# A change to a kernel

A Trainium2 kernel in Tile for eight cores. Each change is traced through the code before it is run; then its result is given, and at the end why.

## The inputs

From the reference program:

~~~python
D_MODEL = 1024
BATCH = 1
SEQ = 256
DEPTH = 1
CHUNK = 64
NORM_EPS = 1e-5
SB_HEADS = 8
SB_HEAD_DIM = 64
SB_WIDTH = SB_HEADS * SB_HEAD_DIM
Q_BLOCK = 128
POOL_WINDOWS = (2, 4, 8, 16)
POOL_GROUPS = len(POOL_WINDOWS)
POOL_GROUP_DIM = 128
POOL_WIDTH = POOL_GROUPS * POOL_GROUP_DIM
MIX_WIDTH = SB_WIDTH + POOL_WIDTH
IN_PROJ_WIDTH = 3 * SB_WIDTH + POOL_WIDTH
N_EXPERTS = 32
TOP_K = 4
D_FF = D_MODEL
SWIGLU_LIMIT = 7.0
SWIGLU_ALPHA = 1.702
EXPERT_BLOCK = 256
kernel_name = "stickbreak_pool_hybrid_moe"
_drawn_inputs = setup_float32
def setup_float32(seed: int = 0) -> dict:
    key = jax.random.key(0)
    ks = jax.random.split(key, 17)
    f32 = jnp.float32
    nrm = lambda k, shape, s: jax.random.normal(k, shape, f32) * s
    L = DEPTH
    return {
        "x": jax.random.normal(ks[0], (BATCH, SEQ, D_MODEL), f32),
        "norm1_g": 1.0 + nrm(ks[1], (L, D_MODEL), 0.02),
        "w_in": nrm(ks[2], (L, D_MODEL, IN_PROJ_WIDTH), D_MODEL ** -0.5),
        "sb_norm_g": 1.0 + nrm(ks[3], (L, SB_WIDTH), 0.02),
        "w_pool": nrm(ks[4], (L, POOL_GROUPS, POOL_GROUP_DIM, POOL_GROUP_DIM), POOL_GROUP_DIM ** -0.5),
        "pool_scale": 1.0 + nrm(ks[5], (L, POOL_GROUPS, POOL_GROUP_DIM), 0.02),
        "w_out": nrm(ks[6], (L, MIX_WIDTH, D_MODEL), MIX_WIDTH ** -0.5),
        "norm2_g": 1.0 + nrm(ks[7], (L, D_MODEL), 0.02),
        "w_router": nrm(ks[8], (L, D_MODEL, N_EXPERTS), D_MODEL ** -0.5),
        "b_router": nrm(ks[9], (L, N_EXPERTS), 0.01),
        "w_gate_up": nrm(ks[10], (L, N_EXPERTS, D_MODEL, 2 * D_FF), D_MODEL ** -0.5),
        "b_gate_up": nrm(ks[11], (L, N_EXPERTS, 2 * D_FF), 0.02),
        "w_down": nrm(ks[12], (L, N_EXPERTS, D_FF, D_MODEL), D_FF ** -0.5),
        "b_down": nrm(ks[13], (L, N_EXPERTS, D_MODEL), 0.02),
        "final_norm_g": 1.0 + nrm(ks[14], (D_MODEL,), 0.02),
    }
def setup_float32(seed=0):
    import zlib
    import numpy as np
    out = dict(_drawn_inputs(seed))
    spreads = {}
    factors = {'b_router': 2.869, 'b_gate_up': 6.653, 'b_down': 7.547, 'final_norm_g': 2.869}
    for name, (base, spread) in spreads.items():
        noise = np.random.default_rng([zlib.crc32(name.encode()), seed]).standard_normal(out[name].shape)
        drawn = base * np.exp(spread * noise) if base else spread * noise
        out[name] = __import__('jax').numpy.asarray(drawn.astype(out[name].dtype))
    for name, factor in factors.items():
        out[name] = (out[name] * factor).astype(out[name].dtype)
    return out
def setup_inputs():
    return {k: jnp.asarray(v).astype(jnp.bfloat16) for k, v in setup_float32(0).items()}
~~~

## The kernel

This version passes the check below.

~~~python
import numpy as np
import concourse.bass as bass
from concourse import mybir
BF = mybir.dt.bfloat16
F32 = mybir.dt.float32
U32 = mybir.dt.uint32
I32 = mybir.dt.int32
A = mybir.AluOpType
ACTF = mybir.ActivationFunctionType
ALL = ("core_a", "core_b", "hbm")
P = 128
CAP = 64
EPS = 1e-5
SYNC = mybir.DependencyInfo(mybir.DependencyClass.Sync, mybir.DependencyReason.DATA)
def input_shard_spec():
    return {
        "w_gate_up": (None, ALL, None, None),
        "b_gate_up": (None, ALL, None),
        "w_down": (None, ALL, None, None),
        "b_down": (None, ALL, None),
    }
def kernel(tc, ins, outs):
    nc = tc.nc
    with nc.allow_non_contiguous_dma(reason="small strided loads"):
        _body(tc, nc, ins, outs[0])
def _body(tc, nc, ins, out):
    from contextlib import ExitStack
    wtab = nc.inline_tensor(
        np.array([[2.0 ** (c // 2 + 1)] for c in range(8)], dtype=np.float32), name="wtab"
    )
    PE_, ACT_, DVE_ = mybir.EngineType.PE, mybir.EngineType.Activation, mybir.EngineType.DVE
    with ExitStack() as es:
        pers = es.enter_context(tc.sbuf_pool(name="pers", bufs=1))
        wpool = es.enter_context(tc.sbuf_pool(name="wts", bufs=3))
        es.enter_context(tc.manual_schedule(engines={PE_, ACT_, DVE_}))
        og = pers.tile([P, 2176], BF, name="og")
        recv1 = og[:].rearrange("p (c n) -> p c n", c=2)
        og8 = og[:, 0:2048].rearrange("p (a n) -> p a n", a=8)
        allh = pers.tile([P, 8, 256], BF, name="allh")
        gk = pers.tile([P, 2, 4], F32, name="gk")
        rsg = pers.tile([P, 2, 1], F32, name="rsg")
        rv = [pers.tile([P, 2, 256], BF, name=f"rv{q}") for q in range(4)]
        cc = es.enter_context(
            tc.collective(
                replica_groups=[list(range(8))],
                shared_outs=[og[:], allh[:], gk[:], rsg[:]] + [r[:] for r in rv],
                sems=9,
            )
        )
        s_rs, s_h, s_g = cc.sems[0:3]
        s_f = cc.sems[3:5]
        s_q = cc.sems[5:9]
        fs = ExitStack()
        front = fs.enter_context(tc.sbuf_pool(name="front", bufs=1))
        ps = ExitStack()
        psF = ps.enter_context(tc.psum_pool(name="psF", bufs=1))
        x_sb = front.tile([P, 2, 1024], BF, name="x_sb", tag="x4")
        gv = front.tile([8, P], BF, name="gv")
        win = front.tile([P, 8, 320], BF, name="win")
        wwin = front.tile([P, 1], F32, name="wwin")
        wo = front.tile([P, 1024], BF, name="wo")
        wr = front.tile([P, 8, 32], BF, name="wr")
        g2p = front.tile([P, 8], BF, name="g2p")
        gsb16 = front.tile([P, 2], BF, name="gsb16")
        wpl = front.tile([P, 64], BF, name="wpl")
        xq = front.tile([32, 1024], BF, name="xq")
        br = front.tile([32, 32], BF, name="br")
        gf = pers.tile([P, 256], BF, name="gf")
        g4 = front.tile([4, 2, 256], BF, name="g4")
        sel4 = front.tile([4, 4, 32], BF, name="sel4")
        bgu = pers.tile([P, 2048], BF, name="bgu")
        bdn = pers.tile([P, 1024], BF, name="bdn")
        dmy = pers.tile([1, 2], F32, name="dmy")
        nc.vector.memset(dmy[:], 0.0)
        nc.scalar.activation(dmy[:, 1:2], dmy[:, 0:1], ACTF.Sigmoid)
        nhalf = pers.tile([P, 1], F32, name="nhalf")
        nc.vector.memset(nhalf[:], -0.5)
        d0i = front.tile([P, P], I32, name="d0i", tag="d0i")
        nc.gpsimd.iota(d0i[:], pattern=[[1, P]], base=0, channel_multiplier=-1)
        dts = front.tile([P, 2, 256], F32, name="dts", tag="aT")
        nc.gpsimd.iota(dts[:], pattern=[[-128, 2], [1, 256]], base=0, channel_multiplier=-1, allow_small_or_imprecise_dtypes=True)
        tp1 = front.tile([P, 256], F32, name="tp1", tag="keep")
        nc.gpsimd.iota(tp1[:], pattern=[[1, 256]], base=1, channel_multiplier=0, allow_small_or_imprecise_dtypes=True)
        iot = pers.tile([P, 64], F32, name="iot")
        nc.gpsimd.iota(iot[:], pattern=[[1, 64]], base=0, channel_multiplier=0, allow_small_or_imprecise_dtypes=True)
        nc.gpsimd.memset(sel4[:], 1.0)
        nc.gpsimd.affine_select(
            out=sel4[:], in_=sel4[:], pattern=[[-1, 4], [0, 32]], compare_op=A.is_equal, fill=0.0, base=0, channel_multiplier=1
        )
        nc.gpsimd.memset(bgu[:], 0.0)
        nc.gpsimd.memset(bdn[:], 0.0)
        wdmas = []
        def load(dst, src):
            return tc.keep_in_program_order(nc.sync.dma_start(out=dst, in_=src))
        def wload(dst, src, ahead=3):
            d = load(dst, src)
            if len(wdmas) >= ahead:
                tc.add_manual_dep(d.ins, wdmas[-ahead].ins.name, SYNC, reason="keep the DMA queue short")
            wdmas.append(d)
        xv = ins["x"][0].rearrange("(c p) d -> p c d", p=P)
        for c in range(2):
            load(x_sb[:, c], xv[:, c])
        load(gv[:], ins["norm1_g"][0].rearrange("(k p) -> k p", p=P))
        pid_a = nc.scalar.partition_id()
        wiv = ins["w_in"][0].rearrange("(k p) n -> p k n", p=P)
        for j in range(3):
            nc.scalar.dma_start(out=win[:, :, 64 * j : 64 * j + 64], in_=wiv[:, :, bass.ds(pid_a * 64 + 512 * j, 64)])
        nc.scalar.dma_start(out=win[:, :, 192:320], in_=wiv[:, :, bass.ds((pid_a // 2) * 128 + 1536, 128)])
        pid = nc.sync.partition_id()
        grp = pid // 2
        load(wwin[:], wtab[bass.ds(pid, 1), :].to_broadcast([P, 1]))
        def late_loads():
            load(wo[0:64], ins["w_out"][0, bass.ds(pid * 64, 64), :])
            yield
            load(wo[64:128], ins["w_out"][0, bass.ds(pid * 64 + 512, 64), :])
            load(g2p[:], ins["norm2_g"][0].rearrange("(p k) -> p k", p=P))
            load(wr[:], ins["w_router"][0].rearrange("(p k) e -> p k e", p=P))
            yield
            load(
                gsb16[0:64, 0:1],
                ins["sb_norm_g"][0, bass.ds(pid * 64, 64)].rearrange("(p o) -> p o", o=1),
            )
            load(
                gsb16[64:128, 1:2],
                ins["pool_scale"][0].rearrange("g d -> (g d)")[bass.ds(pid * 64, 64)].rearrange("(p o) -> p o", o=1),
            )
            yield
            load(
                wpl[:],
                ins["w_pool"][0].rearrange("g c d -> (g c) d")[bass.ds(grp * 128, 128), bass.ds((pid % 2) * 64, 64)],
            )
            yield
            for c in range(2):
                load(xq[c * 16 : c * 16 + 16], ins["x"][0, bass.ds(pid * 32, 32), :].rearrange("(t c) n -> c t n", c=2)[c])
            yield
            load(g4[:, 0], ins["norm2_g"][0].rearrange("(q n) -> q n", q=4))
            load(g4[:, 1], ins["final_norm_g"].rearrange("(q n) -> q n", q=4))
            yield
            load(br[:], ins["b_router"][0:1, :].to_broadcast([32, 32]))
            load(bgu[0:4], ins["b_gate_up"][0])
            load(bdn[0:4], ins["b_down"][0])
        more = late_loads()
        wg, wd = [], []
        for e in range(4):
            g = wpool.tile([P, 8, 2048], BF, name="wg")
            d = wpool.tile([P, 8, 1024], BF, name="wd")
            gsrc = ins["w_gate_up"][0, e].rearrange("(k p) n -> p k n", p=P)
            dsrc = ins["w_down"][0, e].rearrange("(k p) n -> p k n", p=P)
            for i in range(8):
                if e < 3:
                    wload(g[:, i], gsrc[:, i])
                else:
                    b, j, ks = i // 4, i // 2 % 2, slice(i % 2 * 4, i % 2 * 4 + 4)
                    o = slice(j * 1024 + b * 512, j * 1024 + b * 512 + 512)
                    wload(g[:, ks, o], gsrc[:, ks, o])
                if e + i > 0:
                    next(more, None)
            for q in (0, 2, 1, 3):
                for ks in [slice(0, 8)] if e < 3 or q < 3 else [slice(0, 4), slice(4, 6), slice(6, 8)]:
                    wload(d[:, ks, q * 256 : q * 256 + 256], dsrc[:, ks, q * 256 : q * 256 + 256], 3 if ks.start < 6 else 4)
                next(more, None)
            wg.append(g)
            wd.append(d)
        def rsqrt(dst, src, scale, sbuf=False):
            eng = nc.gpsimd if sbuf else nc.vector
            eng.tensor_scalar(dst, src, scale, EPS, A.mult, A.add)
            nc.gpsimd.tensor_tensor(dst, dst, nhalf[:].to_broadcast(list(dst.shape)), A.pow)
        warm = front.tile([P, 512], BF, name="warm", tag="mpool")
        nc.vector.memset(warm[:], 0.0)
        wm_ps = psF.tile([P, 512], F32, name="wm_ps", tag="b4")
        for i in range(7):
            nc.tensor.matmul(wm_ps[:], warm[:, 0:128], warm[:], start=True, stop=True)
        d0 = front.tile([P, P], F32, name="d0", tag="d0")
        nc.vector.tensor_copy(d0[:], d0i[:])
        ident = pers.tile([P, P], BF, name="ident")
        nc.vector.tensor_scalar(ident[:], d0[:], 0.0, None, A.is_equal)
        identf = pers.tile([P, P], F32, name="identf")
        nc.vector.tensor_scalar(identf[:], d0[:], 0.0, None, A.is_equal)
        inv = front.tile([P, 384], F32, name="inv", tag="inv")
        nc.vector.memset(inv[:, 128:256], 0.0)
        nc.vector.tensor_scalar(inv[:, 0:128], d0[:], 0.0, None, A.is_ge)
        nc.vector.tensor_scalar(inv[:, 256:384], d0[:], 0.0, None, A.is_ge)
        neg = front.tile([P, 384], BF, name="neg", tag="neg")
        nc.vector.tensor_scalar(neg[:], inv[:], -1e30, None, A.mult)
        gT_ps = psF.tile([P, 8], BF, name="gT_ps", tag="b7")
        nc.tensor.transpose(gT_ps[:], gv[:], ident[0:8, 0:8])
        gT = front.tile([P, 8], F32, name="gT")
        ss1 = front.tile([P, 2], F32, name="ss1")
        rs1 = front.tile([P, 2], F32, name="rs1")
        junk = front.tile([P, 1024], BF, name="junk", tag="mpool")
        junk2 = front.tile([P, 1024], BF, name="junk2", tag="qkT")
        nc.scalar.activation(junk[:], x_sb[:, 0], ACTF.Square, accum_out=ss1[:, 0:1])
        nc.vector.scalar_tensor_tensor(
            junk2[:], x_sb[:, 1], 1.0, x_sb[:, 1], A.mult, A.mult, accum_out=ss1[:, 1:2]
        )
        nc.vector.tensor_copy(gT[:], gT_ps[:])
        rsqrt(rs1[:], ss1[:], 1.0 / 1024, True)
        hi = front.tile([P, 8, 256], BF, name="hi", tag="hi")
        lo = front.tile([P, 8, 256], BF, name="lo", tag="lo")
        xT_ps = [psF.tile([P, 2, 256], BF, name=f"xT_ps{i}", tag=f"b{i}") for i in range(4)]
        korder = (0, 2, 4, 6, 1, 3, 5, 7)
        for k in korder:
            o = xT_ps[k // 2][:, k % 2]
            for c in range(2):
                nc.tensor.transpose(o[:, c * 128 : c * 128 + 128], x_sb[:, c, k * 128 : k * 128 + 128], ident[:])
            nc.scalar.activation(hi[:, k], o, ACTF.Copy, scale=gT[:, k : k + 1])
            nc.vector.scalar_tensor_tensor(lo[:, k], o, gT[:, k : k + 1], hi[:, k], A.mult, A.subtract)
        rr_ps = psF.tile([P, 256], F32, name="rr_ps", tag="b7")
        for c in range(2):
            nc.tensor.matmul(
                rr_ps[:, c * 128 : c * 128 + 128], rs1[:, c : c + 1].to_broadcast([P, P]), identf[:], start=True, stop=True
            )
        rr = front.tile([P, 256], F32, name="rr", tag="rr")
        nc.scalar.activation(rr[:], rr_ps[:], ACTF.Copy)
        icnt = front.tile([P, 256], F32, name="icnt", tag="qkT")
        nc.vector.tensor_scalar(icnt[:], tp1[:], wwin[:], None, A.min)
        nc.vector.reciprocal(icnt[:], icnt[:])
        mpool = front.tile([P, 2, 256], F32, name="mpool", tag="mpool")
        late = front.tile([P, 1024], F32, name="late", tag="lo")
        nc.vector.tensor_scalar(mpool[:], dts[:], wwin[:], None, A.is_lt)
        nc.vector.scalar_tensor_tensor(mpool[:], dts[:], 0.0, mpool[:], A.is_ge, A.mult)
        nc.vector.tensor_tensor(mpool[:], mpool[:], icnt[:].unsqueeze(1).to_broadcast([P, 2, 256]), A.mult)
        nc.vector.scalar_tensor_tensor(mpool[:], dts[:], 0.0, mpool[:], A.is_equal, A.subtract)
        qk_ps = psF.tile([P, 256], F32, name="qk_ps", tag="b4")
        vu_ps = [psF.tile([P, 192], F32, name=f"vu_ps{c}", tag=f"b{5 + c}") for c in range(2)]
        for n, k in enumerate(korder):
            for i, xt in enumerate((hi, lo)):
                nc.tensor.matmul(qk_ps[:], win[:, k, 0:128], xt[:, k], start=n + i == 0, stop=n + i == 8)
        for c in range(2):
            for n, k in enumerate(korder):
                for i, xt in enumerate((hi, lo)):
                    nc.tensor.matmul(
                        vu_ps[c][:], xt[:, k, c * 128 : c * 128 + 128], win[:, k, 128:320], start=n + i == 0, stop=n + i == 8
                    )
        woT_ps = psF.tile([P, 8, P], BF, name="woT_ps", tag="b2")
        qkT = front.tile([64, 2, 256], F32, name="qkT", tag="qkT")
        nc.vector.tensor_tensor(qkT[:, 0], qk_ps[0:64], rr[0:64], A.mult)
        nc.vector.tensor_tensor(qkT[:, 1], qk_ps[64:128], rr[64:128], A.mult)
        vu = front.tile([P, 2, 192], F32, name="vu")
        for c in range(2):
            nc.scalar.activation(vu[:, c], vu_ps[c][:], ACTF.Copy, scale=rs1[:, c : c + 1])
        z_ps = psF.tile([P, 384], F32, name="z_ps", tag="b0")
        nc.tensor.matmul(z_ps[:], ident[:], neg[:], start=True, stop=False)
        nc.tensor.matmul(z_ps[:, 0:128], qkT[:, 0, 0:128], qkT[:, 1, 0:128], start=False, stop=False)
        nc.tensor.matmul(z_ps[:, 128:384], qkT[:, 0, 128:256], qkT[:, 1, :], start=False, stop=True)
        for k in range(8):
            nc.tensor.transpose(woT_ps[:, k], wo[:].rearrange("m (p k) -> m k p", k=8)[:, k], ident[:])
        keep = front.tile([P, 384], F32, name="keep", tag="keep")
        beta = front.tile([P, 384], F32, name="beta", tag="beta")
        nc.scalar.activation(keep[:], z_ps[:], ACTF.Sigmoid, scale=-0.125)
        nc.scalar.activation(beta[:], z_ps[:], ACTF.Sigmoid, scale=0.125)
        pk = front.tile([P, 385], F32, name="pk", tag="hi")
        nc.gpsimd.memset(pk[:, 384:385], 1.0)
        nc.vector.tensor_tensor_scan(pk[:, 383::-1], keep[:, ::-1], inv[:, ::-1], 1.0, A.mult, A.max)
        nc.vector.tensor_tensor(beta[:], beta[:], pk[:, 1:385], A.mult)
        mp_ps = psF.tile([P, 256], F32, name="mp_ps", tag="b1")
        for sc in range(2):
            nc.tensor.matmul(mp_ps[:], vu[:, sc, 64:192], mpool[:, sc], start=sc == 0, stop=sc == 1)
        g2T = front.tile([P, 8], F32, name="g2T")
        nc.scalar.activation(g2T[:], g2p[:], ACTF.Copy)
        wrf = front.tile([P, 8, 32], F32, name="wrf", tag="qkT")
        wrh = front.tile([P, 2, 8, 32], BF, name="wrh", tag="rr")
        nc.gpsimd.tensor_tensor(wrf[:], wr[:], g2T[:].unsqueeze(2).to_broadcast([P, 8, 32]), A.mult)
        nc.gpsimd.tensor_copy(wrh[:, 0], wrf[:])
        nc.gpsimd.tensor_tensor(wrh[:, 1], wrf[:], wrh[:, 0], A.subtract)
        mp = late[:, 0:256]
        nc.scalar.activation(mp, mp_ps[:], ACTF.Copy, scale=-1.0)
        woT = front.tile([P, 8, P], BF, name="woT", tag="hi")
        nc.scalar.activation(woT[:], woT_ps[:], ACTF.Copy)
        gsc = front.tile([P, 2], F32, name="gsc")
        nc.vector.tensor_copy(gsc[0:64, 0:1], gsb16[0:64, 0:1])
        nc.vector.tensor_copy(gsc[64:128, 1:2], gsb16[64:128, 1:2])
        wplf = front.tile([P, 64], F32, name="wplf")
        nc.vector.tensor_copy(wplf[:], wpl[:])
        aT_ps = psF.tile([P, 384], F32, name="aT_ps", tag="b3")
        for i in range(3):
            nc.tensor.transpose(aT_ps[:, i * 128 : i * 128 + 128], beta[:, i * 128 : i * 128 + 128], identf[:])
        aT = front.tile([P, 384], F32, name="aT", tag="aT")
        nc.vector.tensor_copy(aT[:], aT_ps[:])
        sb_ps = psF.tile([P, 2, 64], F32, name="sb_ps", tag="b4")
        nc.tensor.matmul(sb_ps[:, 0], aT[:, 0:128], vu[:, 0, 0:64], start=True, stop=True)
        nc.tensor.matmul(sb_ps[:, 1], aT[:, 128:256], vu[:, 0, 0:64], start=True, stop=False)
        nc.tensor.matmul(sb_ps[:, 1], aT[:, 256:384], vu[:, 1, 0:64], start=False, stop=True)
        ssb = front.tile([P, 2], F32, name="ssb")
        rsb = front.tile([P, 2], F32, name="rsb")
        jk2 = front.tile([P, 2, 64], F32, name="jk2", tag="d0")
        for c in range(2):
            nc.scalar.activation(jk2[:, c], sb_ps[:, c], ACTF.Square, accum_out=ssb[:, c : c + 1])
        rsqrt(rsb[:], ssb[:], 1.0 / 64, True)
        sbT_ps = psF.tile([64, 256], F32, name="sbT_ps", tag="b5")
        nc.tensor.matmul(sbT_ps[:], vu[:, 0, 0:64], aT[:, 0:256], start=True, stop=False)
        nc.tensor.matmul(sbT_ps[:, 128:256], vu[:, 1, 0:64], aT[:, 256:384], start=False, stop=True)
        pl_ps = psF.tile([P, 256], F32, name="pl_ps", tag="b1")
        nc.tensor.matmul(pl_ps[64:128], wplf[:], mp, start=True, stop=True)
        mixT = late[:, 256:512]
        sbg = late[0:64, 512:768]
        mixb = front.tile([P, 256], BF, name="mixb")
        nc.scalar.activation(sbg, sbT_ps[:], ACTF.Copy, scale=gsc[0:64, 0:1])
        nc.vector.tensor_scalar(mixT[64:128], pl_ps[64:128], gsc[64:128, 1:2], None, A.mult)
        nc.scalar.activation(mixb[64:128], mixT[64:128], ACTF.Copy)
        v_ps = psF.tile([P, 32], F32, name="v_ps", tag="b2")
        for k in range(8):
            for i in range(2):
                nc.tensor.matmul(v_ps[:], woT[:, k], wrh[:, i, k], start=k + i == 0, stop=k + i == 8)
        vr = front.tile([P, 32], F32, name="vr")
        nc.scalar.activation(vr[:], v_ps[:], ACTF.Copy)
        rb_ps = psF.tile([64, 256], F32, name="rb_ps", tag="b7")
        for c in range(2):
            nc.tensor.matmul(
                rb_ps[:, c * 128 : c * 128 + 128], rsb[:, c : c + 1].to_broadcast([P, 64]), identf[:], start=True, stop=True
            )
        nc.vector.tensor_tensor(mixb[0:64], sbg, rb_ps[:], A.mult)
        nc.vector.tensor_tensor(mixT[0:64], sbg, rb_ps[:], A.mult)
        part = front.tile([P, 2, 1088], BF, name="part", tag="x4")
        mv = mixb[:].rearrange("m (p c) -> m c p", c=2)
        mvf = mixT.rearrange("m (p c) -> m c p", c=2)
        pa_ps = []
        for c in range(2):
            for n in range(2):
                o = psF.tile([P, 512], F32, name="pa_ps", tag=("b0", "b2", "b3", "b5")[c * 2 + n])
                nc.tensor.matmul(o[:], mv[:, c], wo[:, n * 512 : n * 512 + 512], start=True, stop=True)
                pa_ps.append(o)
        pl2_ps = psF.tile([P, 2, 32], F32, name="pl2_ps", tag="b4")
        for c in range(2):
            nc.tensor.matmul(pl2_ps[:, c], mvf[:, c], vr[:], start=True, stop=True)
        for c in range(2):
            nc.vector.tensor_copy(part[:, c, 0:512], pa_ps[c * 2][:])
            nc.scalar.activation(part[:, c, 512:1024], pa_ps[c * 2 + 1][:], ACTF.Copy)
        nc.scalar.activation(part[:, :, 1024:1088].bitcast(F32), pl2_ps[:], ACTF.Copy)
        inc = cc.remote_dma_broadcast_einops(recv1.bitcast(F32), part[:].bitcast(F32), remote_sem=s_rs, rearrange="R (S t) c n -> S (R t) c n")
        onesb = pers.tile([P, P], BF, name="onesb")
        nc.gpsimd.memset(onesb[:], 1.0)
        lb = pers.tile([P, P], BF, name="lb")
        nc.vector.tensor_scalar(lb[:], d0i[:], 0.0, None, A.is_gt)
        tmod = front.tile([P, P], I32, name="tmod", tag="inv")
        nc.vector.tensor_scalar(tmod[:], d0i[:], 31, None, A.bitwise_and)
        t16 = front.tile([P, 16], I32, name="t16")
        nc.vector.tensor_scalar(t16[:], d0i[:, 0:16], 15, None, A.bitwise_and)
        bq = pers.tile([P, P], F32, name="bq")
        nc.vector.tensor_scalar(bq[:], tmod[:], 0.0, None, A.is_equal)
        self_ = front.tile([P, 2, 32], F32, name="self_")
        nc.vector.memset(self_[:], 0.0)
        for c in range(2):
            nc.vector.tensor_scalar(self_[:, c, c * 16 : c * 16 + 16], t16[:], 0.0, None, A.is_equal)
        sel = pers.tile([P, 2, 32], BF, name="sel")
        nc.vector.tensor_copy(sel[:], self_[:])
        oh = pers.tile([P, 4, 64], BF, name="oh")
        nc.gpsimd.memset(oh[:], 1.0)
        nc.gpsimd.affine_select(
            out=oh[:], in_=oh[:], pattern=[[-1, 4], [0, 64]], compare_op=A.is_equal, fill=0.0, base=0, channel_multiplier=1
        )
        xqT_ps = psF.tile([P, 8, 32], BF, name="xqT_ps", tag="b7")
        for k in range(8):
            nc.tensor.transpose(xqT_ps[:, k], xq[:].rearrange("t (p k) -> t k p", k=8)[:, k], ident[0:32, 0:32])
        xqT = late[:, 768:1024].bitcast(BF)[:, 0:256].rearrange("p (k n) -> p k n", k=8)
        nc.scalar.activation(xqT, xqT_ps[:], ACTF.Copy)
        g_ps = psF.tile([P, 2, 256], F32, name="g_ps", tag="b4")
        for i in range(2):
            nc.tensor.matmul(g_ps[:, i], sel4[:].rearrange("k q t -> k (q t)"), g4[:, i], start=True, stop=True)
        nc.scalar.activation(gf[:], g_ps[:, 1], ACTF.Copy)
        x2_ps = psF.tile([P, 256], F32, name="x2_ps", tag="b1")
        for q in range(4):
            nc.tensor.matmul(
                x2_ps[q * 32 : q * 32 + 32], ident[0:32, 0:32], xq[:, q * 256 : q * 256 + 256], start=True, stop=False, tile_position=(0, q * 32)
            )
        lg_ps = psF.tile([32, 32], F32, name="lg_ps", tag="b6")
        for k in range(8):
            for i in range(2):
                nc.tensor.matmul(lg_ps[:], xqT[:, k], wrh[:, i, k], start=k + i == 0, stop=False)
        cc.wait_inc(s_rs, inc, acquire=[og[:]])
        for q in range(4):
            for c in range(2):
                nc.tensor.matmul(
                    x2_ps[q * 32 : q * 32 + 32], sel[:, c], recv1[:, c, q * 256 : q * 256 + 256],
                    start=False, stop=c == 1, tile_position=(0, q * 32),
                )
        ss2 = front.tile([P, 1], F32, name="ss2")
        jk3 = front.tile([P, 256], BF, name="jk3", tag="mpool")
        nc.scalar.activation(jk3[:], x2_ps[:], ACTF.Square, accum_out=ss2[:])
        for c in range(2):
            nc.tensor.matmul(lg_ps[:], self_[:, c], recv1[:, c, 1024:1088].bitcast(F32), start=False, stop=c == 1)
        tot_ps = psF.tile([P, 1], F32, name="tot_ps", tag="b7")
        nc.tensor.matmul(tot_ps[:], bq[:], ss2[:], start=True, stop=True)
        rs2 = front.tile([P, 1], F32, name="rs2")
        brf = front.tile([32, 32], F32, name="brf")
        nc.vector.tensor_copy(brf[:], br[:])
        rsqrt(rs2[:], tot_ps[:], 1.0 / 1024)
        x2 = front.tile([P, 256], F32, name="x2", tag="aT")
        nc.vector.tensor_copy(x2[:], x2_ps[:])
        x2hl = pers.tile([P, 2, 256], BF, name="x2hl")
        h2 = front.tile([P, 256], BF, name="h2")
        nc.vector.scalar_tensor_tensor(h2[:], x2[:], rs2[:], g_ps[:, 0], A.mult, A.mult)
        inc = cc.remote_dma_broadcast_einops(
            allh[:], h2[:], remote_sem=s_h, repeat="R (a t) n -> S (R t) a n", sizes={"a": 8, "t": 16}
        )
        cc.wait_inc(s_h, inc, acquire=[allh[:]])
        nc.gpsimd.tensor_copy(x2hl[:, 0], x2[:])
        nc.gpsimd.tensor_tensor(x2hl[:, 1], x2[:], x2hl[:, 0], A.subtract)
        lg = front.tile([32, 32], F32, name="lg")
        nc.vector.scalar_tensor_tensor(lg[:], lg_ps[:], rs2[0:32], brf[:], A.mult, A.add)
        m8 = front.tile([32, 8], F32, name="m8")
        nc.vector.max(m8[:], lg[:])
        ix = front.tile([32, 8], U32, name="ix")
        nc.vector.max_index(ix[:], m8[:], lg[:])
        nm = front.tile([32, 1], F32, name="nm")
        nc.vector.tensor_scalar(nm[:], m8[:, 0:1], -1.0, None, A.mult)
        ex = front.tile([32, 4], F32, name="ex")
        en = front.tile([32, 4], F32, name="en")
        sm = front.tile([32, 1], F32, name="sm")
        nc.scalar.activation(en[:], m8[:, 0:4], ACTF.Sigmoid, bias=m8[:, 0:1], scale=-1.0)
        nc.scalar.activation(ex[:], m8[:, 0:4], ACTF.Sigmoid, bias=nm[:])
        ixf = front.tile([32, 8], F32, name="ixf")
        nc.vector.tensor_copy(ixf[:], ix[:])
        t3 = front.tile([32, 32, 4], F32, name="t3", tag="neg")
        nc.vector.tensor_tensor(
            t3[:], iot[0:32, 0:32].unsqueeze(2).to_broadcast([32, 32, 4]), ixf[:, 0:4].unsqueeze(1).to_broadcast([32, 32, 4]), A.is_equal
        )
        nc.vector.reciprocal(en[:], en[:])
        nc.vector.tensor_tensor(ex[:], ex[:], en[:], A.mult)
        nc.vector.tensor_reduce(sm[:], ex[:], axis=mybir.AxisListType.X, op=A.add)
        nc.vector.reciprocal(sm[:], sm[:])
        nc.vector.tensor_scalar(ex[:], ex[:], sm[:], None, A.mult)
        nc.vector.tensor_tensor(t3[:], t3[:], ex[:].unsqueeze(1).to_broadcast([32, 32, 4]), A.mult)
        gl = front.tile([32, 32], F32, name="gl")
        nc.vector.tensor_reduce(gl[:], t3[:], axis=mybir.AxisListType.X, op=A.add)
        inc = cc.remote_dma_broadcast_einops(
            gk[:], gl[:], remote_sem=s_g, rearrange="R (c t) (S e) -> S (R t) c e", sizes={"c": 2, "S": 8}
        )
        cc.wait_inc(s_g, inc, acquire=[gk[:]])
        ps.close()
        fs.close()
        moe = es.enter_context(tc.sbuf_pool(name="moe", bufs=1))
        ps = ExitStack()
        psC = ps.enter_context(tc.psum_pool(name="psC", bufs=1))
        mk = moe.tile([P, 2, 4], F32, name="mk")
        mkb = moe.tile([P, 2, 4], BF, name="mkb")
        nc.vector.tensor_scalar(mk[:], gk[:], 0.0, None, A.is_gt)
        nc.vector.tensor_copy(mkb[:], mk[:])
        pos_ps = psC.tile([P, 3, 4], F32, name="pos_ps")
        for c in range(2):
            nc.tensor.matmul(pos_ps[:, 2], onesb[:], mkb[:, c], start=c == 0, stop=c == 1)
        nc.tensor.matmul(pos_ps[:, 0], lb[:], mkb[:, 0], start=True, stop=True)
        nc.tensor.matmul(pos_ps[:, 1], lb[:], mkb[:, 1], start=True, stop=False)
        nc.tensor.matmul(pos_ps[:, 1], onesb[:], mkb[:, 0], start=False, stop=True)
        posm = moe.tile([P, 2, 4], F32, name="posm")
        nc.vector.scalar_tensor_tensor(posm[:], pos_ps[:, 0:2], 1.0, mk[:], A.add, A.mult)
        nc.vector.tensor_scalar(posm[:], posm[:], -1.0, None, A.add)
        eq = moe.tile([P, 2, 4, 64], BF, name="eq")
        for c in range(2):
            nc.vector.tensor_tensor(
                eq[:, c], iot[:].unsqueeze(1).to_broadcast([P, 4, 64]), posm[:, c].unsqueeze(2).to_broadcast([P, 4, 64]), A.is_equal
            )
        most = moe.tile([1, 1], F32, name="most")
        over = moe.tile([1, 1], I32, name="over")
        nc.vector.tensor_reduce(most[:], pos_ps[0:1, 2], axis=mybir.AxisListType.X, op=A.max)
        nc.vector.tensor_scalar(over[:], most[:], CAP + 0.5, None, A.is_gt)
        gb = moe.tile([P, 2, 4], BF, name="gb")
        nc.vector.tensor_copy(gb[:], gk[:])
        pg = moe.tile([P, 2, 4, 2, 64], BF, name="pg")
        for c in range(2):
            for dup in range(2):
                nc.gpsimd.tensor_tensor(
                    pg[:, c, :, dup], eq[:, c], gb[:, c].unsqueeze(2).to_broadcast([P, 4, 64]), A.mult
                )
        xg = moe.tile([P, 8, 256], BF, name="xg")
        for i in range(4):
            xg_ps = psC.tile([P, 2, 256], F32, name=f"xg_ps{i}")
            for hh in range(2):
                for c in range(2):
                    nc.tensor.matmul(
                        xg_ps[:, hh], allh[:, i * 2 + c, hh * 128 : hh * 128 + 128], eq[:, c].rearrange("p e s -> p (e s)"),
                        start=c == 0, stop=c == 1,
                    )
            if i % 2:
                nc.scalar.activation(xg[:, 2 * i : 2 * i + 2], xg_ps[:], ACTF.Copy)
            else:
                nc.vector.tensor_copy(xg[:, 2 * i : 2 * i + 2], xg_ps[:])
        ps.close()
        psD = es.enter_context(tc.psum_pool(name="psD", bufs=1))
        wk = es.enter_context(tc.sbuf_pool(name="wk", bufs=2))
        pgt = moe.tile([P, 4, 2, P], BF, name="pgt")
        cmb = [[psD.tile([P, 2, 2, 128], F32, name=f"cmb{i}{dh}") for dh in range(2)] for i in range(2)]
        def combine(e, q, ys):
            for c in range(2):
                for dh in range(2):
                    nc.tensor.matmul(
                        cmb[q // 2][dh][:, q % 2, c], pgt[dh * 64 : dh * 64 + 64, e, c], ys[dh * 64 : dh * 64 + 64],
                        start=e == 0 and c + q % 2 == 0, stop=e == 3, tile_position=(dh * 64, 0), skip_group_check=True,
                    )
        def gate_up(e, out, j, hh, o, n):
            a = j * 1024 + hh * 512 + o
            tp = (0, hh * 64)
            yield lambda: nc.tensor.matmul(out, oh[:, e], bgu[:, a : a + n], start=True, stop=False, tile_position=tp)
            for k in range(8):
                yield lambda: nc.tensor.matmul(
                    out, xg[:, k, e * 64 : e * 64 + 64], wg[e][:, k, a : a + n], start=False, stop=k == 7, tile_position=tp
                )
        def down(e, ht, out, qs, dh):
            tp = (0, dh * 64)
            wdv = wd[e][:].rearrange("p k (q h n) -> p k q h n", q=4, h=2)
            bdv = bdn[:].rearrange("p (q h n) -> p q h n", q=4, h=2)
            yield lambda: nc.tensor.matmul(out, oh[:, e], bdv[:, qs, dh], start=True, stop=False, tile_position=tp)
            for f in range(8):
                hh, j = (f // 4, f % 4) if e < 3 else (f // 2 % 2, f // 4 * 2 + f % 2)
                yield lambda: nc.tensor.matmul(
                    out, ht[:, j, hh * 64 : hh * 64 + 64], wdv[:, f, qs, dh], start=False, stop=f == 7, tile_position=tp
                )
        def together(*streams, at=None):
            for i, fns in enumerate(zip(*streams)):
                if at and i in at:
                    at[i]()
                for fn in fns:
                    fn()
        def keep_warm(out, n):
            for _ in range(n):
                nc.tensor.matmul(out, ident[:], warm2[:, 0 : out.shape[-1]], start=True, stop=True)
        warm2 = moe.tile([P, 256], BF, name="warm2")
        nc.gpsimd.memset(warm2[:], 0.0)
        hts = {}
        def transposed(e, ha, gs):
            if e not in hts:
                hts[e] = psD.tile([P, 4, P], BF, name="ht_ps"), wk.tile([P, 4, P], BF, name="ht")
            ht_ps, ht = hts[e]
            js = range(gs.start // 128, gs.stop // 128)
            for j in js:
                nc.tensor.transpose(ht_ps[:, j], ha[:, j * 128 : j * 128 + 128], ident[:])
            nc.scalar.activation(ht[:, js.start : js.stop], ht_ps[:, js.start : js.stop], ACTF.Copy)
        def act_tiles():
            return [wk.tile([P, 512], dt, name=n) for n, dt in (("gt", F32), ("up", F32), ("sg", F32), ("ha", BF))]
        def first_half(e, at=None):
            gu = [psD.tile([P, 512], F32, name=n) for n in ("guA", "guB")]
            together(*[gate_up(e, gu[j][hh * 64 : hh * 64 + 64], j, hh, 0, 512) for j in range(2) for hh in range(2)], at=at)
            gt, up, sg, ha = act_tiles()
            nc.vector.tensor_scalar(gt[:], gu[0][:], 7.0, None, A.min)
            nc.scalar.activation(sg[:], gt[:], ACTF.Sigmoid, scale=1.702)
            nc.vector.tensor_scalar(up[:], gu[1][:], 7.0, -7.0, A.min, A.max)
            nc.vector.scalar_tensor_tensor(up[:], up[:], 1.0, gt[:], A.add, A.mult)
            nc.vector.tensor_tensor(ha[:], up[:], sg[:], A.mult)
            return ha
        def down_all(e, tag="y_ps", at=None):
            y_ps = psD.tile([P, 4, 128], F32, name="y_ps", tag=tag)
            ys = wk.tile([P, 4, 128], BF, name="ys")
            together(*[down(e, hts[e][1], y_ps[dh * 64 : dh * 64 + 64], slice(0, 4), dh) for dh in range(2)], at=at)
            nc.vector.tensor_copy(ys[:], y_ps[:])
            return ys
        def combine_all(e, ys):
            for q in range(4):
                combine(e, q, ys[:, q])
        def full_T(e, ha):
            return lambda: transposed(e, ha, slice(0, 512))
        ha0 = first_half(0)
        pgt_ps = psD.tile([P, 4, 2, P], BF, name="pgt_ps", tag="y_ps")
        for e in range(4):
            for c in range(2):
                nc.tensor.transpose(pgt_ps[:, e, c], pg[:, c, e].rearrange("p a s -> p (a s)"), ident[:])
        nc.vector.tensor_copy(pgt[:], pgt_ps[:])
        ha1 = first_half(1, at={6: full_T(0, ha0)})
        ys0 = down_all(0)
        ha2 = first_half(2, at={2: lambda: combine_all(0, ys0), 6: full_T(1, ha1)})
        ys1 = down_all(1, at={7: full_T(2, ha2)})
        combine_all(1, ys1)
        ys2 = down_all(2, tag="guB")
        flag = nc.values_load(over[0:1, 0:1], engines=(PE_, ACT_, DVE_), min_val=0, max_val=1)
        with tc.If(flag > 0, preferred_fallthrough_block=True):
            _overflow(tc, nc, ins, wpool, psD, allh, gk, posm, ident, oh, bgu, bdn, cmb)
        e = 3
        gt, up, sg, ha = act_tiles()
        def block(b, j, tag, at=None):
            g = psD.tile([P, 256], F32, name=f"g{j}", tag=tag)
            if b == 1:
                keep_warm(g[:], 6)
            together(*[gate_up(e, g[hh * 64 : hh * 64 + 64], j, hh, b * 512 - hh * 256, 256) for hh in range(2)], at=at)
            bs = slice(b * 256, b * 256 + 256)
            if j == 0:
                nc.vector.tensor_scalar(gt[:, bs], g[:], 7.0, None, A.min)
                nc.scalar.activation(sg[:, bs], gt[:, bs], ACTF.Sigmoid, scale=1.702)
                nc.vector.tensor_tensor(gt[:, bs], gt[:, bs], sg[:, bs], A.mult)
            else:
                nc.vector.tensor_scalar(up[:, bs], g[:], 7.0, -7.0, A.min, A.max)
                nc.vector.scalar_tensor_tensor(ha[:, bs], up[:, bs], 1.0, gt[:, bs], A.add, A.mult)
        block(0, 0, "guA")
        combine_all(2, ys2)
        block(0, 1, "y_ps")
        xo = {}
        def residual(qs, tag):
            t = psD.tile([P, 256], F32, name="xo_ps", tag=tag)
            for q in qs:
                xo[q] = t[q * 32 : q * 32 + 32]
                for i in range(2):
                    nc.tensor.matmul(
                        xo[q], ident[:, q * 32 : q * 32 + 32], x2hl[:, i], start=i == 0, stop=False, tile_position=(0, q * 32)
                    )
        residual((0,), "guB")
        block(1, 0, "guA", at={4: lambda: transposed(e, ha, slice(0, 256))})
        block(1, 1, "y_ps")
        ssf = moe.tile([P, 1], F32, name="ssf")
        jk = moe.tile([P, 256], BF, name="jk")
        order = (0, 2, 1, 3)
        incs, ys3 = {}, {}
        def last_down(i, at=None):
            q = order[i]
            y_ps = psD.tile([P, 128], F32, name="y_ps3", tag=("guA", "y_ps")[i % 2])
            keep_warm(y_ps[:], (6, 3, 0, 0)[i])
            ys3[q] = wk.tile([P, 128], BF, name="ys3")
            together(*[down(e, hts[e][1], y_ps[dh * 64 : dh * 64 + 64], q, dh) for dh in range(2)], at=at)
            nc.vector.tensor_copy(ys3[q][:], y_ps[:])
        def send(i):
            q = order[i]
            combine(e, q, ys3[q][:])
            cb = wk.tile([P, 2, 2, 128], BF, name="cb", bufs=4)
            nc.vector.tensor_copy(cb[:, :, 0], cmb[q // 2][0][:, q % 2])
            nc.scalar.activation(cb[:, :, 1], cmb[q // 2][1][:, q % 2], ACTF.Copy)
            incs[q] = cc.remote_dma_broadcast_einops(
                rv[q][:], cb[:].rearrange("p c h n -> p c (h n)"), remote_sem=s_q[q],
                rearrange="R (S t) c n -> S (R t) c n",
            )
        last_down(0, at={5: lambda: transposed(e, ha, slice(256, 512))})
        epst = moe.tile([P, 1], F32, name="epst")
        nc.gpsimd.memset(epst[:], EPS)
        nc.scalar.activation(dmy[:, 1:2], dmy[:, 0:1], ACTF.Sqrt)
        oo = moe.tile([P, 256], BF, name="oo")
        inc_o = []
        def receive(i):
            q = order[i]
            cc.wait_inc(s_q[q], incs[q], acquire=[rv[q][:]])
            for c in range(2):
                nc.tensor.matmul(xo[q], sel[:, c], rv[q][:, c], start=False, stop=c == 1, tile_position=(0, q * 32))
        def gather(i):
            q = order[i]
            qp = slice(q * 32, q * 32 + 32)
            if i == 3:
                nc.scalar.activation(jk[qp], xo[q], ACTF.Square, accum_out=ssf[qp])
            nc.vector.tensor_tensor(oo[qp], xo[q], gf[qp], A.mult)
            if i < 3:
                nc.scalar.activation(jk[qp], xo[q], ACTF.Square, accum_out=ssf[qp])
            inc_o.append(
                cc.remote_dma_broadcast_einops(
                    og8[:, 2 * q : 2 * q + 2], oo[qp], remote_sem=s_f[0], repeat="R (c t) n -> S (R t) c n", sizes={"c": 2, "t": 16}
                )
            )
        for i in range(1, 4):
            last_down(i)
            send(i - 1)
            if i == 1:
                residual((2,), "ht_ps")
        receive(0)
        send(3)
        residual((1,), "cmb00")
        residual((3,), "cmb01")
        gather(0)
        for i in range(1, 4):
            receive(i)
            gather(i)
        totf = psD.tile([P, 1], F32, name="totf", tag="y_ps")
        nc.tensor.matmul(totf[:], bq[:], ssf[:], start=True, stop=True)
        rsf = moe.tile([P, 1], F32, name="rsf")
        nc.scalar.activation(rsf[:], totf[:], ACTF.Sqrt, bias=epst[:], scale=1.0 / 1024)
        nc.vector.reciprocal(rsf[:], rsf[:])
        inc_r = cc.remote_dma_broadcast_einops(
            rsg[:], rsf[0:32], remote_sem=s_f[1], repeat="R (c t) n -> S (R t) c n", sizes={"c": 2, "t": 16}
        )
        ov = out[0].rearrange("(p c) n -> p c n", c=2)
        ogv = og8.rearrange("p (q c) n -> p c q n", c=2)
        cc.wait_inc(s_f[0], sum(inc_o), acquire=[og8])
        cc.wait_inc(s_f[1], inc_r, acquire=[rsg[:]])
        res = moe.tile([P, 2, 4, 256], BF, name="res")
        for c in range(2):
            for h, eng in enumerate((nc.sync, nc.scalar)):
                qs = slice(h * 2, h * 2 + 2)
                nc.vector.tensor_scalar(res[:, c, qs], ogv[:, c, qs], rsg[:, c], None, A.mult)
                eng.dma_start(out=ov[:, c, h * 512 : h * 512 + 512], in_=res[:, c, qs].rearrange("p q n -> p (q n)"))
def _overflow(tc, nc, ins, wpool, psum, allh, gk, posm, ident, oh, bgu, bdn, cmb):
    area = wpool.tile([P, 8, 2048], BF, name="wg")
    ws = wpool.tile([P, 8, 1024], BF, name="wd")
    flat = area[:].rearrange("p a b -> p (a b)")
    def part(lo, hi, dt=BF):
        return flat[:, lo:hi] if dt == BF else flat[:, lo:hi].bitcast(dt)
    hT = part(0, 2048).rearrange("p (k c n) -> p k c n", k=8, c=2)
    fT = part(2048, 4096).rearrange("p (k c n) -> p k c n", k=8, c=2)
    acc = part(4096, 8192, F32).rearrange("p (c n) -> p c n", c=2)
    accb = part(8192, 10240).rearrange("p (c n) -> p c n", c=2)
    gt, up, sg = (part(10240 + 512 * i, 10752 + 512 * i, F32) for i in range(3))
    ha = part(11776, 12032)
    gm = part(12032, 12048, F32).rearrange("p (c e) -> p c e", c=2)
    arrived = tc.alloc_semaphore("ov_arrived")
    def load(pairs):
        with tc.tile_critical(done={(arrived, 16 * len(pairs)): [ws]}):
            for dst, src in pairs:
                nc.scalar.dma_start(out=dst, in_=src).then_inc(arrived, 16)
    nc.vector.tensor_scalar(gm, posm[:], CAP - 0.5, None, A.is_gt)
    nc.vector.tensor_tensor(gm, gm, gk[:], A.mult)
    nc.vector.memset(acc, 0.0)
    for i in range(4):
        t_ps = psum.tile([P, 2, 2, P], BF, name="ov_t", tag="ht_ps")
        for hh in range(2):
            for c in range(2):
                nc.tensor.transpose(t_ps[:, hh, c], allh[:, i * 2 + c, hh * 128 : hh * 128 + 128], ident[:])
        nc.vector.tensor_copy(hT[:, 2 * i : 2 * i + 2], t_ps[:])
    for e in range(4):
        one = oh[:, e, 0:1].to_broadcast([P, P])
        gsrc = ins["w_gate_up"][0, e].rearrange("(k p) n -> p k n", p=P)
        dsrc = ins["w_down"][0, e].rearrange("(k p) n -> p k n", p=P)
        for b in range(4):
            load([(ws[:, :, j * 256 : j * 256 + 256], gsrc[:, :, j * 1024 + b * 256 : j * 1024 + b * 256 + 256]) for j in range(2)])
            for c in range(2):
                gu = [psum.tile([P, 256], F32, name=f"ov_gu{j}", tag=("guA", "guB")[j]) for j in range(2)]
                for j in range(2):
                    o = j * 1024 + b * 256
                    nc.tensor.matmul(gu[j][:], one, bgu[:, o : o + 256], start=True, stop=False)
                    for k in range(8):
                        nc.tensor.matmul(gu[j][:], hT[:, k, c], ws[:, k, j * 256 : j * 256 + 256], start=False, stop=k == 7)
                nc.vector.tensor_scalar(gt, gu[0][:], 7.0, None, A.min)
                nc.scalar.activation(sg, gt, ACTF.Sigmoid, scale=1.702)
                nc.vector.tensor_scalar(up, gu[1][:], 7.0, -7.0, A.min, A.max)
                nc.vector.scalar_tensor_tensor(up, up, 1.0, gt, A.add, A.mult)
                nc.vector.tensor_tensor(ha, up, sg, A.mult)
                t_ps = psum.tile([P, 2, P], BF, name="ov_t", tag="ht_ps")
                for hh in range(2):
                    nc.tensor.transpose(t_ps[:, hh], ha[:, hh * 128 : hh * 128 + 128], ident[:])
                nc.vector.tensor_copy(fT[:, 2 * b : 2 * b + 2, c], t_ps[:])
        for n in range(2):
            ns = slice(n * 512, n * 512 + 512)
            load([(ws[:, :, 0:512], dsrc[:, :, ns])])
            for c in range(2):
                y = psum.tile([P, 512], F32, name="ov_y", tag="y_ps")
                nc.tensor.matmul(y[:], one, bdn[:, ns], start=True, stop=False)
                for f in range(8):
                    nc.tensor.matmul(y[:], fT[:, f, c], ws[:, f, 0:512], start=False, stop=f == 7)
                nc.vector.scalar_tensor_tensor(acc[:, c, ns], y[:], gm[:, c, e : e + 1], acc[:, c, ns], A.mult, A.add)
    nc.vector.tensor_copy(accb, acc)
    av = accb.rearrange("p c (i r h n) -> p i h r c n", i=2, r=2, h=2)
    for i in range(2):
        for dh in range(2):
            nc.tensor.matmul(cmb[i][dh][:], ident[:], av[:, i, dh], start=False, stop=False, skip_group_check=True)
    nc.tensor.addr_align(256)
~~~

## The check

Each version is built for the chip and then run in the instruction-level simulator with its race detector on. The run must end, and the outputs must be finite and agree with the reference within bounds. A version can fail by a data race, a semaphore race, a deadlock, NaN or inf, wrong values, a read of memory that it has not written, or a refusal by the build. The simulator fills memory that was never written with NaN and refuses most reads of bytes that still belong to an earlier tile. Tile gives a tile its slot at its first write; tiles of one tag take their slots in the order in which the code first writes them, while other ready work may be reordered; a deadlock over slots is found when the kernel is built.

## Change 1, to the kernel above

~~~diff
--- before.py
+++ after.py
@@ -26,7 +26,7 @@
 def _body(tc, nc, ins, out):
     from contextlib import ExitStack
     wtab = nc.inline_tensor(
-        np.array([[2.0 ** (c // 2 + 1)] for c in range(8)], dtype=np.float32), name="wtab"
+        np.array([[2.0 ** (c // 2 + 1), 32.0 * c] for c in range(8)], dtype=np.float32), name="wtab"
     )
     PE_, ACT_, DVE_ = mybir.EngineType.PE, mybir.EngineType.Activation, mybir.EngineType.DVE
     with ExitStack() as es:
@@ -57,7 +57,8 @@
         x_sb = front.tile([P, 2, 1024], BF, name="x_sb", tag="x4")
         gv = front.tile([8, P], BF, name="gv")
         win = front.tile([P, 8, 320], BF, name="win")
-        wwin = front.tile([P, 1], F32, name="wwin")
+        wpid = front.tile([P, 2], F32, name="wpid")
+        wwin = wpid[:, 0:1]
         wo = front.tile([P, 1024], BF, name="wo")
         wr = front.tile([P, 8, 32], BF, name="wr")
         g2p = front.tile([P, 8], BF, name="g2p")
@@ -81,6 +82,8 @@
         nc.gpsimd.iota(dts[:], pattern=[[-128, 2], [1, 256]], base=0, channel_multiplier=-1, allow_small_or_imprecise_dtypes=True)
         tp1 = front.tile([P, 256], F32, name="tp1", tag="keep")
         nc.gpsimd.iota(tp1[:], pattern=[[1, 256]], base=1, channel_multiplier=0, allow_small_or_imprecise_dtypes=True)
+        own = front.tile([P, 2, 2, 16], F32, name="own", tag="d0")
+        nc.gpsimd.iota(own[:], pattern=[[128, 2], [-1, 2], [-2, 16]], base=0, channel_multiplier=1, allow_small_or_imprecise_dtypes=True)
         iot = pers.tile([P, 64], F32, name="iot")
         nc.gpsimd.iota(iot[:], pattern=[[1, 64]], base=0, channel_multiplier=0, allow_small_or_imprecise_dtypes=True)
         nc.gpsimd.memset(sel4[:], 1.0)
@@ -108,7 +111,7 @@
         nc.scalar.dma_start(out=win[:, :, 192:320], in_=wiv[:, :, bass.ds((pid_a // 2) * 128 + 1536, 128)])
         pid = nc.sync.partition_id()
         grp = pid // 2
-        load(wwin[:], wtab[bass.ds(pid, 1), :].to_broadcast([P, 1]))
+        load(wpid[:], wtab[bass.ds(pid, 1), :].to_broadcast([P, 2]))
         def late_loads():
             load(wo[0:64], ins["w_out"][0, bass.ds(pid * 64, 64), :])
             yield
@@ -129,9 +132,6 @@
                 wpl[:],
                 ins["w_pool"][0].rearrange("g c d -> (g c) d")[bass.ds(grp * 128, 128), bass.ds((pid % 2) * 64, 64)],
             )
-            yield
-            for c in range(2):
-                load(xq[c * 16 : c * 16 + 16], ins["x"][0, bass.ds(pid * 32, 32), :].rearrange("(t c) n -> c t n", c=2)[c])
             yield
             load(g4[:, 0], ins["norm2_g"][0].rearrange("(q n) -> q n", q=4))
             load(g4[:, 1], ins["final_norm_g"].rearrange("(q n) -> q n", q=4))
@@ -212,12 +212,14 @@
             )
         rr = front.tile([P, 256], F32, name="rr", tag="rr")
         nc.scalar.activation(rr[:], rr_ps[:], ACTF.Copy)
+        selx = front.tile([P, 2, 32], BF, name="selx")
+        nc.vector.tensor_scalar(selx[:], own[:].rearrange("p a c t -> p a (c t)"), wpid[:, 1:2], None, A.is_equal)
         icnt = front.tile([P, 256], F32, name="icnt", tag="qkT")
-        nc.vector.tensor_scalar(icnt[:], tp1[:], wwin[:], None, A.min)
+        nc.vector.tensor_scalar(icnt[:], tp1[:], wwin, None, A.min)
         nc.vector.reciprocal(icnt[:], icnt[:])
         mpool = front.tile([P, 2, 256], F32, name="mpool", tag="mpool")
         late = front.tile([P, 1024], F32, name="late", tag="lo")
-        nc.vector.tensor_scalar(mpool[:], dts[:], wwin[:], None, A.is_lt)
+        nc.vector.tensor_scalar(mpool[:], dts[:], wwin, None, A.is_lt)
         nc.vector.scalar_tensor_tensor(mpool[:], dts[:], 0.0, mpool[:], A.is_ge, A.mult)
         nc.vector.tensor_tensor(mpool[:], mpool[:], icnt[:].unsqueeze(1).to_broadcast([P, 2, 256]), A.mult)
         nc.vector.scalar_tensor_tensor(mpool[:], dts[:], 0.0, mpool[:], A.is_equal, A.subtract)
@@ -245,6 +247,10 @@
         nc.tensor.matmul(z_ps[:, 128:384], qkT[:, 0, 128:256], qkT[:, 1, :], start=False, stop=True)
         for k in range(8):
             nc.tensor.transpose(woT_ps[:, k], wo[:].rearrange("m (p k) -> m k p", k=8)[:, k], ident[:])
+        xq_ps = [psF.tile([32, 512], F32, name=f"xq_ps{n}", tag=("b4", "b6")[n]) for n in range(2)]
+        for n in range(2):
+            for c in range(2):
+                nc.tensor.matmul(xq_ps[n][:], selx[:, c], x_sb[:, c, n * 512 : n * 512 + 512], start=c == 0, stop=c == 1)
         keep = front.tile([P, 384], F32, name="keep", tag="keep")
         beta = front.tile([P, 384], F32, name="beta", tag="beta")
         nc.scalar.activation(keep[:], z_ps[:], ACTF.Sigmoid, scale=-0.125)
@@ -267,6 +273,8 @@
         nc.scalar.activation(mp, mp_ps[:], ACTF.Copy, scale=-1.0)
         woT = front.tile([P, 8, P], BF, name="woT", tag="hi")
         nc.scalar.activation(woT[:], woT_ps[:], ACTF.Copy)
+        for n in range(2):
+            nc.scalar.activation(xq[:, n * 512 : n * 512 + 512], xq_ps[n][:], ACTF.Copy)
         gsc = front.tile([P, 2], F32, name="gsc")
         nc.vector.tensor_copy(gsc[0:64, 0:1], gsb16[0:64, 0:1])
         nc.vector.tensor_copy(gsc[64:128, 1:2], gsb16[64:128, 1:2])
@@ -628,10 +636,10 @@
         def gather(i):
             q = order[i]
             qp = slice(q * 32, q * 32 + 32)
-            if i == 3:
+            if i >= 2:
                 nc.scalar.activation(jk[qp], xo[q], ACTF.Square, accum_out=ssf[qp])
             nc.vector.tensor_tensor(oo[qp], xo[q], gf[qp], A.mult)
-            if i < 3:
+            if i < 2:
                 nc.scalar.activation(jk[qp], xo[q], ACTF.Square, accum_out=ssf[qp])
             inc_o.append(
                 cc.remote_dma_broadcast_einops(
@@ -664,11 +672,10 @@
         cc.wait_inc(s_f[0], sum(inc_o), acquire=[og8])
         cc.wait_inc(s_f[1], inc_r, acquire=[rsg[:]])
         res = moe.tile([P, 2, 4, 256], BF, name="res")
-        for c in range(2):
-            for h, eng in enumerate((nc.sync, nc.scalar)):
-                qs = slice(h * 2, h * 2 + 2)
-                nc.vector.tensor_scalar(res[:, c, qs], ogv[:, c, qs], rsg[:, c], None, A.mult)
-                eng.dma_start(out=ov[:, c, h * 512 : h * 512 + 512], in_=res[:, c, qs].rearrange("p q n -> p (q n)"))
+        for n, (c, qs) in enumerate(((0, slice(0, 1)), (0, slice(1, 2)), (0, slice(2, 4)), (1, slice(0, 2)), (1, slice(2, 4)))):
+            eng = (nc.sync, nc.scalar)[n % 2]
+            nc.vector.tensor_scalar(res[:, c, qs], ogv[:, c, qs], rsg[:, c], None, A.mult)
+            eng.dma_start(out=ov[:, c, qs.start * 256 : qs.stop * 256], in_=res[:, c, qs].rearrange("p q n -> p (q n)"))
 def _overflow(tc, nc, ins, wpool, psum, allh, gk, posm, ident, oh, bgu, bdn, cmb):
     area = wpool.tile([P, 8, 2048], BF, name="wg")
     ws = wpool.tile([P, 8, 1024], BF, name="wd")
~~~

### Trace

1. The hunks, in order.
 - `wtab` becomes [8, 2], with a second column 32·c.
 - `wwin` becomes a view of the new tile `wpid` [P, 2].
 - `own` [P,2,2,16] F32, tag `d0`, is written by a GpSimd iota.
 - The load fills `wpid` by a broadcast.
 - The `xq` DMA loads and one `yield` go.
 - `selx` [P,2,32] BF is written on VectorE. `wwin[:]` becomes `wwin` at two places.
 - `xq_ps` is two [32,512] F32 tiles, tags `b4` and `b6`, written by four matmuls.
 - Two ScalarE copies fill `xq`.
 - `gather` moves one Square earlier for i = 2.
 - The output writes are cut into five pieces instead of four.

2. Table and load. `wtab[bass.ds(pid, 1), :]` is [1, 2], broadcast to [P, 2], and `wpid` is [P, 2] F32, so the shapes agree. Column 0 holds 2^(pid//2+1), as before; column 1 holds 32·pid. Both pointer scalars are F32 [P, 1] views in SBUF. The write precedes `selx`, `icnt` and `mpool` through Tile's tracked dependency on `wpid`.

3. Values in `own`. Is the selection the one that the removed loads made? The iota gives p + 128a − c − 2t. Equality with 32·pid means 128a + p = 32·pid + 2t + c. `x_sb` holds token 128a + p at [p, a]. Column c·16 + t therefore selects token 32·pid + 2t + c. The old loads put `"(t c) n -> c t n"` row t of half c at partition c·16 + t: the same token. For pid 0, t = 0, c = 1 it is token 1 at row 16; for pid 7, t = 15, c = 1 it is token 255 at row 31. Both agree.

4. The slot of `own`. The pool `front` has `bufs=1`, so tag `d0` has one slot. Its users, by first write in the code, are:
 - `own`, by `nc.gpsimd.iota(own[:], ...)`;
 - `d0`, by `nc.vector.tensor_copy(d0[:], d0i[:])`, after the warm matmuls;
 - `jk2`, by the Square over `sb_ps`.

 Slot sizes are 256, 512 and 512 bytes, so the slot does not grow.

5. Who reads `own` last? Its one reader is `nc.vector.tensor_scalar(selx[:], own[:]..., wpid[:, 1:2], None, A.is_equal)`, placed after the ScalarE copy into `rr`. On VectorE the printed order from `d0` onward is: copy to `d0`, `ident`, `identf`, the `inv` writes, `neg`, the `junk2` square, the copy to `gT`, eight writes of `lo`, then `selx`. So `d0` is written first and `selx` well after it.

6. Can `d0` take the slot before `own` is released? `own` takes the slot with its first write. `d0` is the second user, and first writes of one tag happen in code order, so `d0` cannot go ahead of `own`. The copy to `d0` thus waits for the release of `own`, which waits for `selx`.

7. Can `selx` run before the copy to `d0`? It needs only `own` and `wpid`, so the data would allow it. But `tc.manual_schedule(engines={PE_, ACT_, DVE_})` names VectorE, and the argument's name says that the written order is kept on those engines. With that order, `selx` stands behind the copy to `d0`, and the copy to `d0` stands behind the release that `selx` must make. That is a cycle: VectorE cannot pass `tensor_copy(d0[:], d0i[:])`. The order in between gives no way out either: `lo` needs `xT_ps`, whose transposes read `ident`, which reads `d0`.

8. Do the other iotas have the same shape? `dts` has tag `aT` and is last read by the `mpool` lines, before `aT` is written. `tp1` has tag `keep` and is last read by `icnt`, before `keep`. There the reader stands ahead of the next user on the in-order engines, the reverse of `own` and `d0`.

9. PSUM of `xq_ps`. Each tile is 512 F32 = 2048 bytes, one bank. `b4` goes `qk_ps`, `xq_ps0`, `sb_ps`; `qk_ps` is read by the two `qkT` lines, ahead of the new matmuls' need. `b6` goes `vu_ps1`, `xq_ps1`, `lg_ps`; `vu_ps1` is read by the ScalarE copy into `vu`. The `xq` copies on ScalarE follow `woT`, which needs only earlier TensorE work plus the `mp` copy, so `sb_ps` later obtains `b4` without a loop. Start and stop go c = 0 start, c = 1 stop, one group per bank.

10. `xq` contents. Each output is a one-hot times a bf16 value plus zeros, accumulated in F32, and the copy to bf16 returns the bf16 token exactly. `x_sb` shares tag `x4` with `part`, which is written much later. `xq` is read by the transposes and `x2_ps` matmuls after both copies. This region is sound taken alone.

11. `gather`. For i = 2 the Square now precedes the multiply; both only read `xo[q]`, and `jk` and `ssf` keep their rows `qp`. Every q still has one Square and one multiply.

12. Output pieces. c = 0 covers q 0, 1 and 2–3; c = 1 covers 0–1 and 2–3. Columns 0–255, 256–511, 512–1023, then 0–511, 512–1023: all written once. The queues alternate sync, scalar, sync, scalar, sync.

13. Weighing. The wait cycle in steps 6 and 7 does not depend on timing: it follows from one slot, first writes in code order and the VectorE order. Nothing else found fails. A slot cycle of this kind is found when the kernel is built, which falls under deadlock rather than a refusal for space or operand. The forecast is a deadlock over the slot of tag `d0`.

Verdict before the run: it deadlocks (chance of passing: 4 in 100).

### Result

The version deadlocked.

~~~text
concourse.bass_interp.DeadlockException: Deadlock detected!
Tile d0_246 (needed by I-247, InstTensorCopy from kernel.py::174) is waiting for a slot of tag 'd0' (without tag= or offset=, a tile's tag is its name) of pool 'front' (bufs=1); all of that tag's slots are held by own_146.
Tile wg_220 (needed by I-222, InstDMACopy from kernel.py::97) is waiting for a slot of tag 'wg' (without tag= or offset=, a tile's tag is its name) of pool 'wts' (bufs=3); all of that tag's slots are held by wg_166, wg_192, wg_206.
If the tiles on a line above must be live at the same time, raise bufs= for their tag or give some of them another tag.
Core 0, ins I-223, InstDMACopy from kernel.py::97 deadlocked waiting for instruction I-222, InstDMACopy from kernel.py::97 to start in instruction I-223
Core 0, ins I-224, InstDMACopy from kernel.py::97 deadlocked waiting for instruction I-223, InstDMACopy from kernel.py::97 to start in instruction I-224
Core 0, ins I-228, InstDMACopy from kernel.py::97 deadlocked waiting for instruction I-227, InstDMACopy from kernels/tile_own_c3987bfc
~~~

## Trying a fix

Steps 6 and 7 found this: `d0_246`, needed by I-247, the copy to `d0`, waits for the one slot of tag `d0`, held by `own_146`. A repair can use a slot whose next user follows `selx`; tag `beta` has one, without growing.

~~~diff
--- before.py
+++ after.py
@@ -83,5 +83,5 @@
         tp1 = front.tile([P, 256], F32, name="tp1", tag="keep")
         nc.gpsimd.iota(tp1[:], pattern=[[1, 256]], base=1, channel_multiplier=0, allow_small_or_imprecise_dtypes=True)
-        own = front.tile([P, 2, 2, 16], F32, name="own", tag="d0")
+        own = front.tile([P, 2, 2, 16], F32, name="own", tag="beta")
         nc.gpsimd.iota(own[:], pattern=[[128, 2], [-1, 2], [-2, 16]], base=0, channel_multiplier=1, allow_small_or_imprecise_dtypes=True)
         iot = pers.tile([P, 64], F32, name="iot")
~~~

`own` takes 256 of the 1536 bytes of tag `beta`, whose other user is first written by a Sigmoid after `z_ps`. `selx` needs only `own`, `wpid` and earlier VectorE work, none of which needs `beta`, so the release comes. The `wg` wait should go with the first cycle. The risk is a hidden fault: `selx` adds 128 bytes to a nearly full SBUF, and tags `b4` and `b6` gain users. Both look sound by count and order. Chance of passing: 90 in 100.

The patched version passed the check.

The run confirms that with `own` in tag `beta` the build gets past the wait and the whole change meets the check; the patched version was not run on a chip. It does not prove the moved Square or the five output pieces one by one. The patch cures the fault and gives up nothing: the `beta` Sigmoid already waits through `z_ps` for `qkT`, which follows `selx` on VectorE. Writing `selx` before the copy to `d0` is another place to mend.

## Why change 1 failed

The deciding rule, a slot taken at the first write and first writes of one tag in code order, comes from the check's text. The order on VectorE comes from `tc.manual_schedule(engines={PE_, ACT_, DVE_})`. In the kernel before change 1, `d0` was the first user of its tag, so nothing held the slot.

On a chip. The build stops while the instructions are being ordered, so no program exists and nothing reaches a chip.

The trace in hindsight. One clause is false. Step 9 says that `woT` needs only earlier TensorE work plus the `mp` copy, but `woT` shares tag `hi` with `pk`, so its write also waits for the VectorE multiply into `beta` that reads `pk`. That multiply needs only work that stands earlier in the code, so the step's conclusion, no loop over `b4`, stands.

Steps 4 to 7 decided it. The sizes recount as stated: `own` is 2·2·16·4 = 256 bytes, `d0` is 128·4 = 512, and `jk2` is 2·64·4 = 512.

Step 7 read the effect of `manual_schedule` from its argument's name, and the message fits that reading.

Steps 8 to 12 cleared the other places: tags `aT` and `keep`, banks `b4` and `b6`, the contents of `xq`, the moved Square and the five output pieces. The failing version stopped before any of them was tested; the patched version, which changes only the tag of `own`, passes the check with all of them in place.

To carry over. When a new tile joins an existing tag of a `bufs=1` pool, find its last reader and the first write of the tag's next user. The reader must not wait for that write, either through the written order of an engine or through a chain of data and slots. If both are on one engine kept in written order, the reader must therefore come first.
